# HGRN level and diagonal score matmuls issued as 64-wide diagonal blocks

A Trainium2 kernel in raw Bass, reviewed for correctness before it was run.

## The reference

~~~python
import jax, jax.numpy as jnp
from jax import lax
import numpy as np
import math
D_MODEL = 1024
BATCH = 1
SEQ = 512
DEPTH = 1
HG_HEADS = 8
HG_DK = 128
HG_DV = D_MODEL // HG_HEADS
HG_CHUNK = 64
RET_HEADS = 8
RET_DV = D_MODEL // RET_HEADS
RET_DK = RET_DV // 2
RET_CHUNK = 128
ROPE_BASE = 10000.0
EPS = 1e-6
HG_Q = HG_HEADS * HG_DK
HG_V = HG_HEADS * HG_DV
RET_Q = RET_HEADS * RET_DK
RET_V = RET_HEADS * RET_DV
SPLITS = [HG_Q, HG_Q, HG_V, HG_V, RET_Q, RET_Q, RET_V, RET_V, D_MODEL, D_MODEL]
D_IN = sum(SPLITS)
def rms_norm(x, g):
    xf = x.astype(jnp.float32)
    y = xf * lax.rsqrt(jnp.mean(xf * xf, axis=-1, keepdims=True) + EPS)
    return (y * g.astype(jnp.float32)).astype(x.dtype)
def head_rms_norm(o, g):
    H, d = o.shape[-2], o.shape[-1]
    y = o * lax.rsqrt(jnp.mean(o * o, axis=-1, keepdims=True) + EPS)
    y = y * g.astype(jnp.float32).reshape(H, d)
    return y.reshape(o.shape[0], o.shape[1], H * d)
def rotary(t, pos):
    dk = t.shape[-1]
    inv_freq = 1.0 / (ROPE_BASE ** jnp.linspace(0.0, 1.0, dk // 2, dtype=jnp.float32))
    ang = pos.astype(jnp.float32)[:, None] * inv_freq[None, :]
    cos = jnp.cos(ang)[None, :, None, :]
    sin = jnp.sin(ang)[None, :, None, :]
    t1, t2 = t[..., : dk // 2], t[..., dk // 2:]
    return jnp.concatenate([t1 * cos - t2 * sin, t1 * sin + t2 * cos], axis=-1)
def hgrn2_chunkwise(q, fpre, v, lb):
    B, L, H, dk = q.shape
    dv = v.shape[-1]
    C = HG_CHUNK
    N = L // C
    q = jax.nn.silu(q)
    lbh = lb.astype(jnp.float32).reshape(H, dk)
    f = lbh + (1.0 - lbh) * jax.nn.sigmoid(fpre)
    k = 1.0 - f
    logf = jnp.log(f)
    def to_chunks(t):
        return t.reshape(B, N, C, H, t.shape[-1]).transpose(1, 0, 3, 2, 4)
    mask = jnp.tril(jnp.ones((C, C), dtype=bool))[:, :, None]
    def step(S, inp):
        qc, kc, lfc, vc = inp
        b = jnp.cumsum(lfc, axis=2)
        inter = jnp.einsum('bhtd,bhde->bhte', qc * jnp.exp(b), S)
        diff = b[:, :, :, None, :] - b[:, :, None, :, :]
        decay = jnp.exp(jnp.where(mask, diff, -jnp.inf))
        A = jnp.einsum('bhtsd,bhsd->bhts', qc[:, :, :, None, :] * decay, kc)
        intra = jnp.einsum('bhts,bhse->bhte', A, vc)
        b_last = b[:, :, -1:, :]
        S_new = jnp.exp(b_last[:, :, 0, :])[..., None] * S + jnp.einsum(
            'bhsd,bhse->bhde', kc * jnp.exp(b_last - b), vc)
        return S_new, inter + intra
    S0 = jnp.zeros((B, H, dk, dv), jnp.float32)
    _, o = lax.scan(step, S0, (to_chunks(q), to_chunks(k), to_chunks(logf), to_chunks(v)))
    return o.transpose(1, 0, 3, 2, 4).reshape(B, L, H, dv)
def retention_chunkwise(q, k, v):
    B, L, H, dk = q.shape
    dv = v.shape[-1]
    C = RET_CHUNK
    N = L // C
    log_gamma = jnp.log(1.0 - jnp.exp2(-5.0 - jnp.arange(H, dtype=jnp.float32)))
    k = k * (dk ** -0.5)
    qc = q.reshape(B, N, C, H, dk).transpose(0, 3, 1, 2, 4)
    kc = k.reshape(B, N, C, H, dk).transpose(0, 3, 1, 2, 4)
    vc = v.reshape(B, N, C, H, dv).transpose(0, 3, 1, 2, 4)
    idx = jnp.arange(C, dtype=jnp.float32)
    rel = idx[:, None] - idx[None, :]
    Dm = jnp.where(rel >= 0, jnp.exp(log_gamma[:, None, None] * jnp.maximum(rel, 0.0)), 0.0)
    scores = jnp.einsum('bhnid,bhnjd->bhnij', qc, kc) * Dm[:, None]
    intra = jnp.einsum('bhnij,bhnje->bhnie', scores, vc)
    zeta = jnp.exp(log_gamma[:, None] * (C - 1.0 - idx))
    chunk_state = jnp.einsum('bhnjd,bhnje->bhnde', kc * zeta[:, None, :, None], vc)
    chunk_decay = jnp.exp(log_gamma * C)[None, :, None, None]
    def step(R, s):
        return chunk_decay * R + s, R
    R0 = jnp.zeros((B, H, dk, dv), jnp.float32)
    _, R_prev = lax.scan(step, R0, chunk_state.transpose(2, 0, 1, 3, 4))
    R_prev = R_prev.transpose(1, 2, 0, 3, 4)
    xi = jnp.exp(log_gamma[:, None] * (idx + 1.0))
    cross = jnp.einsum('bhnid,bhnde->bhnie', qc * xi[:, None, :, None], R_prev)
    return (intra + cross).transpose(0, 2, 3, 1, 4).reshape(B, L, H, dv)
def first_inputs(seed: int = 0) -> dict:
    key = jax.random.key(seed)
    ks = jax.random.split(key, 12)
    f32 = jnp.float32
    x = jax.random.normal(ks[0], (BATCH, SEQ, D_MODEL), f32)
    c = jax.random.normal(ks[1], (BATCH, D_MODEL), f32)
    norm_g = 1.0 + 0.05 * jax.random.normal(ks[2], (DEPTH, D_MODEL), f32)
    w_ada = 0.5 * D_MODEL ** -0.5 * jax.random.normal(ks[3], (DEPTH, D_MODEL, 3 * D_MODEL), f32)
    b_ada = 0.02 * jax.random.normal(ks[4], (DEPTH, 3 * D_MODEL), f32)
    w_in = D_MODEL ** -0.5 * jax.random.normal(ks[5], (DEPTH, D_MODEL, D_IN), f32)
    hg_lb_logits = 0.5 * jax.random.normal(ks[6], (DEPTH + 1, HG_Q), f32)
    hg_norm_g = 1.0 + 0.05 * jax.random.normal(ks[7], (DEPTH, HG_V), f32)
    ret_norm_g = 1.0 + 0.05 * jax.random.normal(ks[8], (DEPTH, RET_V), f32)
    w_out = D_MODEL ** -0.5 * jax.random.normal(ks[9], (DEPTH, D_MODEL, D_MODEL), f32)
    final_g = 1.0 + 0.05 * jax.random.normal(ks[10], (D_MODEL,), f32)
    return {"x": x, "c": c, "norm_g": norm_g, "w_ada": w_ada, "b_ada": b_ada,
            "w_in": w_in, "hg_lb_logits": hg_lb_logits, "hg_norm_g": hg_norm_g,
            "ret_norm_g": ret_norm_g, "w_out": w_out, "final_g": final_g}
def first_block(x, c, norm_g, w_ada, b_ada, w_in, hg_lb_logits, hg_norm_g, ret_norm_g, w_out, final_g):
    B, L, D = x.shape
    pos = jnp.arange(L, dtype=jnp.int32)
    lower_bounds = jnp.cumsum(jax.nn.softmax(hg_lb_logits.astype(jnp.float32), axis=0), axis=0)
    offsets = np.cumsum([0] + SPLITS)[1:-1].tolist()
    for layer in range(DEPTH):
        mod = jax.nn.silu(c) @ w_ada[layer] + b_ada[layer]
        shift, scale, gate = jnp.split(mod[:, None, :], 3, axis=-1)
        h = rms_norm(x, norm_g[layer]) * (1.0 + scale) + shift
        proj = h @ w_in[layer]
        (hq, hf, hi, hz, rq, rk, rv, rz, ga, gb) = jnp.split(proj, offsets, axis=-1)
        f32 = jnp.float32
        oA = hgrn2_chunkwise(hq.astype(f32).reshape(B, L, HG_HEADS, HG_DK),
                             hf.astype(f32).reshape(B, L, HG_HEADS, HG_DK),
                             hi.astype(f32).reshape(B, L, HG_HEADS, HG_DV),
                             lower_bounds[layer])
        uA = head_rms_norm(oA, hg_norm_g[layer]) * jax.nn.silu(hz.astype(f32))
        qB = rotary(rq.astype(f32).reshape(B, L, RET_HEADS, RET_DK), pos)
        kB = rotary(rk.astype(f32).reshape(B, L, RET_HEADS, RET_DK), pos)
        oB = retention_chunkwise(qB, kB, rv.astype(f32).reshape(B, L, RET_HEADS, RET_DV))
        uB = head_rms_norm(oB, ret_norm_g[layer]) * jax.nn.silu(rz.astype(f32))
        m = (jax.nn.sigmoid(ga.astype(f32)) * uA + jax.nn.sigmoid(gb.astype(f32)) * uB).astype(x.dtype)
        x = x + gate * (m @ w_out[layer])
    return rms_norm(x, final_g)
DEPTH_2 = 2
N_A_LAYERS = DEPTH_2 // 2
N_B_LAYERS = DEPTH_2 - N_A_LAYERS
CONV_WIDTH = 31
HEAD_DIM = 64
N_HEADS = D_MODEL // HEAD_DIM
N_KV_HEADS = N_HEADS // 4
GROUP = N_HEADS // N_KV_HEADS
WINDOW = 128
BLOCK = 128
N_BUCKETS = 32
MAX_DISTANCE = 128
D_FF = -(-8 * D_MODEL // (3 * 256)) * 256
NEG_INF = -1e30
def rmsnorm(x, g):
    xf = x.astype(jnp.float32)
    xf = xf * lax.rsqrt(jnp.mean(xf * xf, axis=-1, keepdims=True) + EPS)
    return (xf * g.astype(jnp.float32)).astype(x.dtype)
def layernorm(x, g, b):
    xf = x.astype(jnp.float32)
    mu = jnp.mean(xf, axis=-1, keepdims=True)
    var = jnp.mean(jnp.square(xf - mu), axis=-1, keepdims=True)
    y = (xf - mu) * lax.rsqrt(var + EPS) * g.astype(jnp.float32) + b.astype(jnp.float32)
    return y.astype(x.dtype)
def swiglu_ffn(x, w_up, w_down):
    gate, up = jnp.split(x @ w_up, 2, axis=-1)
    return (jax.nn.silu(gate) * up) @ w_down
def conformer_conv(x, w_pw1, b_pw1, w_dw, b_dw, ln_g, ln_b, w_pw2, b_pw2):
    a = jax.nn.glu(x @ w_pw1 + b_pw1, axis=-1)
    y = lax.conv_general_dilated(
        a, w_dw[:, None, :].astype(a.dtype), window_strides=(1,),
        padding=((CONV_WIDTH - 1, 0),),
        dimension_numbers=('NWC', 'WIO', 'NWC'),
        feature_group_count=D_MODEL) + b_dw
    y = jax.nn.silu(layernorm(y, ln_g, ln_b))
    return y @ w_pw2 + b_pw2
def t5_causal_bucket(dist):
    max_exact = N_BUCKETS // 2
    d = jnp.maximum(dist, 0)
    log_ratio = jnp.log(jnp.maximum(d, 1).astype(jnp.float32) / max_exact) / math.log(MAX_DISTANCE / max_exact)
    large = max_exact + (log_ratio * (N_BUCKETS - max_exact)).astype(jnp.int32)
    large = jnp.minimum(large, N_BUCKETS - 1)
    return jnp.where(d < max_exact, d, large)
def banded_sink_attention(q, k, v, sinks, rel_bias):
    B, S = q.shape[0], q.shape[1]
    nb = S // BLOCK
    qb = q.reshape(B, nb, BLOCK, N_KV_HEADS, GROUP, HEAD_DIM)
    kb = k.reshape(B, nb, BLOCK, N_KV_HEADS, HEAD_DIM)
    vb = v.reshape(B, nb, BLOCK, N_KV_HEADS, HEAD_DIM)
    pad = ((0, 0), (1, 0), (0, 0), (0, 0), (0, 0))
    k_band = jnp.concatenate([jnp.pad(kb, pad)[:, :-1], kb], axis=2)
    v_band = jnp.concatenate([jnp.pad(vb, pad)[:, :-1], vb], axis=2)
    s = jnp.einsum('bnqhgd,bnkhd->bnhgqk', qb, k_band,
                   preferred_element_type=jnp.float32) * (HEAD_DIM ** -0.5)
    qi = jnp.arange(BLOCK, dtype=jnp.int32)
    kj = jnp.arange(2 * BLOCK, dtype=jnp.int32)
    dist = qi[:, None] + BLOCK - kj[None, :]
    in_window = (dist >= 0) & (dist < WINDOW)
    bias = rel_bias.astype(jnp.float32)[t5_causal_bucket(dist)]
    bias = jnp.transpose(bias, (2, 0, 1)).reshape(N_KV_HEADS, GROUP, BLOCK, 2 * BLOCK)
    key_pos = (jnp.arange(nb, dtype=jnp.int32)[:, None] - 1) * BLOCK + kj[None, :]
    mask = in_window[None, :, :] & (key_pos >= 0)[:, None, :]
    s = jnp.where(mask[None, :, None, None], s + bias, NEG_INF)
    sink = sinks.astype(jnp.float32).reshape(N_KV_HEADS, GROUP, 1, 1)
    m = jnp.maximum(jnp.max(s, axis=-1, keepdims=True), sink)
    p = jnp.exp(s - m)
    probs = p / (jnp.sum(p, axis=-1, keepdims=True) + jnp.exp(sink - m))
    o = jnp.einsum('bnhgqk,bnkhd->bnqhgd', probs.astype(v.dtype), v_band)
    return o.reshape(B, S, N_HEADS * HEAD_DIM)
def second_inputs(seed: int = 0) -> dict:
    key = jax.random.key(seed)
    ks = jax.random.split(key, 24)
    f32 = jnp.float32
    D, HD, KVD = D_MODEL, N_HEADS * HEAD_DIM, N_KV_HEADS * HEAD_DIM
    nrm = lambda k, shape, scale: jax.random.normal(k, shape, f32) * scale
    gain = lambda k, shape: 1.0 + 0.05 * jax.random.normal(k, shape, f32)
    return {
        "x": jax.random.normal(ks[0], (BATCH, SEQ, D), f32),
        "norm_mix": gain(ks[1], (DEPTH_2, D)),
        "norm_ffn": gain(ks[2], (DEPTH_2, D)),
        "conv_w_pw1": nrm(ks[3], (N_A_LAYERS, D, 2 * D), D ** -0.5),
        "conv_b_pw1": nrm(ks[4], (N_A_LAYERS, 2 * D), 0.02),
        "conv_w_dw": nrm(ks[5], (N_A_LAYERS, CONV_WIDTH, D), CONV_WIDTH ** -0.5),
        "conv_b_dw": nrm(ks[6], (N_A_LAYERS, D), 0.02),
        "conv_ln_g": gain(ks[7], (N_A_LAYERS, D)),
        "conv_ln_b": nrm(ks[8], (N_A_LAYERS, D), 0.02),
        "conv_w_pw2": nrm(ks[9], (N_A_LAYERS, D, D), D ** -0.5),
        "conv_b_pw2": nrm(ks[10], (N_A_LAYERS, D), 0.02),
        "norm_kv": gain(ks[11], (D,)),
        "w_kv": nrm(ks[12], (D, 2 * KVD), D ** -0.5),
        "w_q": nrm(ks[13], (N_B_LAYERS, D, HD), D ** -0.5),
        "w_o": nrm(ks[14], (N_B_LAYERS, HD, D), HD ** -0.5),
        "sinks": nrm(ks[15], (N_B_LAYERS, N_HEADS), 0.5),
        "rel_bias": nrm(ks[16], (N_BUCKETS, N_HEADS), 0.5),
        "ffn_w_up": nrm(ks[17], (DEPTH_2, D, 2 * D_FF), D ** -0.5),
        "ffn_w_down": nrm(ks[18], (DEPTH_2, D_FF, D), D_FF ** -0.5),
        "norm_final": gain(ks[19], (D,)),
    }
def second_block(x, norm_mix, norm_ffn, conv_w_pw1, conv_b_pw1, conv_w_dw, conv_b_dw,
              conv_ln_g, conv_ln_b, conv_w_pw2, conv_b_pw2, norm_kv, w_kv, w_q, w_o,
              sinks, rel_bias, ffn_w_up, ffn_w_down, norm_final):
    B, S = x.shape[0], x.shape[1]
    h = x
    k_shared = v_shared = None
    for l in range(DEPTH_2):
        if l < N_A_LAYERS:
            i = l
            h = h + conformer_conv(rmsnorm(h, norm_mix[l]), conv_w_pw1[i], conv_b_pw1[i],
                                   conv_w_dw[i], conv_b_dw[i], conv_ln_g[i], conv_ln_b[i],
                                   conv_w_pw2[i], conv_b_pw2[i])
        else:
            if l == N_A_LAYERS:
                kv = rmsnorm(h, norm_kv) @ w_kv
                k_flat, v_flat = jnp.split(kv, 2, axis=-1)
                k_shared = k_flat.reshape(B, S, N_KV_HEADS, HEAD_DIM)
                v_shared = v_flat.reshape(B, S, N_KV_HEADS, HEAD_DIM)
            j = l - N_A_LAYERS
            q = (rmsnorm(h, norm_mix[l]) @ w_q[j]).reshape(B, S, N_HEADS, HEAD_DIM)
            attn = banded_sink_attention(q, k_shared, v_shared, sinks[j], rel_bias)
            h = h + attn @ w_o[j]
        h = h + swiglu_ffn(rmsnorm(h, norm_ffn[l]), ffn_w_up[l], ffn_w_down[l])
    return rmsnorm(h, norm_final)
def setup_inputs(seed=0):
    out = dict(first_inputs(seed))
    for name, value in second_inputs(seed + 1).items():
        if name != "x":
            out[name + "_2"] = value
    return out
def reference(
    x, c, norm_g, w_ada, b_ada, w_in, hg_lb_logits, hg_norm_g, ret_norm_g, w_out, final_g,
    norm_mix_2, norm_ffn_2, conv_w_pw1_2, conv_b_pw1_2, conv_w_dw_2, conv_b_dw_2, conv_ln_g_2,
    conv_ln_b_2, conv_w_pw2_2, conv_b_pw2_2, norm_kv_2, w_kv_2, w_q_2, w_o_2, sinks_2,
    rel_bias_2, ffn_w_up_2, ffn_w_down_2, norm_final_2,
):
    x = first_block(
        x, c, norm_g, w_ada, b_ada, w_in, hg_lb_logits, hg_norm_g, ret_norm_g, w_out, final_g,
    )
    return second_block(
        x, norm_mix_2, norm_ffn_2, conv_w_pw1_2, conv_b_pw1_2, conv_w_dw_2, conv_b_dw_2,
        conv_ln_g_2, conv_ln_b_2, conv_w_pw2_2, conv_b_pw2_2, norm_kv_2, w_kv_2, w_q_2, w_o_2,
        sinks_2, rel_bias_2, ffn_w_up_2, ffn_w_down_2, norm_final_2,
    )
_drawn_inputs = setup_inputs
def setup_inputs(seed=0):
    import zlib
    import numpy as np
    out = dict(_drawn_inputs(seed))
    spreads = {}
    factors = {'norm_g': 3.268,
     'b_ada': 3.12,
     'hg_lb_logits': 7.003,
     'hg_norm_g': 8.0,
     'ret_norm_g': 8.0,
     'conv_b_pw1_2': 3.627,
     'conv_ln_b_2': 3.868,
     'norm_kv_2': 4.274,
     'sinks_2': 8.0}
    for name, (base, spread) in spreads.items():
        noise = np.random.default_rng([zlib.crc32(name.encode()), seed]).standard_normal(out[name].shape)
        drawn = base * np.exp(spread * noise) if base else spread * noise
        out[name] = __import__('jax').numpy.asarray(drawn.astype(out[name].dtype))
    for name, factor in factors.items():
        out[name] = (out[name] * factor).astype(out[name].dtype)
    return out
~~~

## The kernel before

This version passed the check below.

Parts that the change does not touch are left out, as marked.

~~~python
from contextlib import ExitStack
import numpy as np
import concourse.bass as bass
from concourse import mybir
F32 = mybir.dt.float32
F32R = mybir.dt.float32r
I32 = mybir.dt.int32
ACT = mybir.ActivationFunctionType
ALU = mybir.AluOpType
AX_X = mybir.AxisListType.X
P = 128
T = 512
D = 1024
KC = D // P
NT = T // P
SLOTS = 4
EPS = 1e-6
HEADS = 8
PAIRS = HEADS // 2
LEVELS = 7
TINY = 1e-19
RET_DK = 64
ROT_HALF = RET_DK // 2
TAPS = 31
PAD = TAPS - 1
FF_CHUNKS = 22
FF_PARTS = (8, 8, 6)
HALF = KC // 2
TH = T // 2
PAIRED = tuple(c + h * HALF for c in range(HALF) for h in range(2))
AH = 16
KVH = 4
HD = 64
BAND = 256
REACH = 383
NEG = -1e30
ADA_CHUNKS = 2 * KC
DVE_CHUNKS = (0, 2, 3, 4)
POOL_CHUNK = 1
SHARED_CHUNK = 2
SHARED_AT = 29
PART_CHUNK = 4
PART_AT = 16
PE_FIRST = 4
PE_CONV = KC - PE_FIRST
POOL_TAPS_FROM = 6
POOL_TAPS = [(POOL_CHUNK, k) for k in range(TAPS)] + [(SHARED_CHUNK, k) for k in range(SHARED_AT, TAPS)]
TAP_BANKS = (0, 2, 3)
TAP_RUNS = (8, 10, 12, 12, 12, 12, 12)
def tap_schedule():
# ... lines 51 to 53 left out
    for upto in range(1, KC + 1):
        left = sum(stop[c] - done[c] for c in DVE_CHUNKS)
        run = []
        for _ in range(TAP_RUNS[upto - 1] if upto < KC else left):
            new = [c for c in DVE_CHUNKS if c < upto and c not in bank and c not in order]
            if new and free:
                bank[new[0]] = free.pop(0)
                last[new[0]] = -1
            c = min(bank, key=lambda c: last[c])
            run.append((c, done[c], bank[c], done[c] == stop[c] - 1))
            done[c] += 1
# ... lines 65 to 71 left out
TAP_PLAN, TAPS_END = tap_schedule()
FOLD = 4
TAP_SETS = -(-TAPS // FOLD)
GROUP = P // FOLD
SPREAD = (TAP_SETS - 1) * FOLD + T
FIRST_SETS = (PART_AT // FOLD,) + (0,) * (PE_CONV - 1)
GLU = PAD + T + 2
XB_PAD = 200
PAIR_CHUNKS = 20
GATE_CHUNKS = (8, 9)
HEAD_LOW_AFTER = {16: ((0, 0),), 17: ((0, 1),), 20: ((1, 0), (1, 1))}
LOW_ORDER = (3, 4, 5, 6, 7, 12, 10, 11) + tuple(range(13, PAIR_CHUNKS + 3))
def phase_starts():
    sizes = [("pairs", PAIRS * PAIR_CHUNKS), ("w_out", KC), ("pw1", 2 * KC), ("pw2", KC)]
    for layer in range(2):
        if layer == 1:
            sizes += [("kv", 4), ("q", KC), ("w_o", KC)]
        for part, n in enumerate(FF_PARTS):
            sizes += [(f"up{layer}{part}", 2 * n), (f"down{layer}{part}", KC)]
    at, starts = 0, {}
    for name, n in sizes:
# ... lines 93 to 96 left out
START, QUADS = phase_starts()
VEC = {}
# ... lines 99 to 105 left out
VECS = _at
CONSTS = 16 * 4
LN = "natural_log_exp_and_others"
PAIR_STEPS = 29
TURNED = (0, 2, 1, 3)
LAST_LOW = 2
# ... lines 112 to 130 left out
def program(nc, weights, ada_in, xT, x_turned, vec_in, sinks_in, rel_in, ret_tab, lvl_in, eye_in, tri_in, hot_in, ident_in, taps_in,
            rel_scratch, glu_scratch, outT):
    ctx = ExitStack()
    with ctx:
        def sb(name, shape, dt=F32, where=ctx):
            return where.enter_context(nc.sbuf_tensor(name, shape, dt))
        def sem(name):
            return ctx.enter_context(nc.semaphore(name))
# ... lines 139 to 168 left out
        tri = sb("tri", [P, T], where=first)
        lvl_mask = sb("lvl_mask", [P, LEVELS, T // 2], I32, where=first)
        eye_mask = sb("eye_mask", [P, P], I32, where=first)
        lower = sb("lower", [P, KC], where=first)
# ... lines 173 to 183 left out
        mixed = sb("mixed", [P, KC, T], where=first)
        packed = sb("packed", [P, 2, LEVELS, T // 2], where=first)
        q = sb("q", [P, 2, T], where=first)
        key = sb("key", [P, 2, T], where=first)
        cum = sb("cum", [P, 2, T], where=first)
        forget = sb("forget", [P, 2, T], where=first)
# ... lines 190 to 255 left out
        gps = ctx.enter_context(nc.psum_tensor("gps", [P, SLOTS, T], F32))
        aps = ctx.enter_context(nc.psum_tensor("aps", [P, 4, T], F32))
# ... lines 258 to 351 left out
        diff_made = sem("diff_made")
        diff_high = sem("diff_high")
        diff_low = sem("diff_low")
        first_low = sem("first_low")
        product_done = sem("product_done")
        partial_copied = sem("partial_copied")
        scaled = sem("scaled")
        block_high = sem("block_high")
        block_ready = sem("block_ready")
        mix_made = sem("mix_made")
        mix_high = sem("mix_high")
        mix_ready = sem("mix_ready")
        silu_ready = sem("silu_ready")
        ff_ready = sem("ff_ready")
        ff_hi = sem("ff_hi")
        ff_lo = sem("ff_lo")
        half_done = sem("half_done")
        half_added = sem("half_added")
        y_ready = sem("y_ready")
        out_done = sem("out_done")
        def vcol(name, c=0):
            return vec[:, VEC[name] + c:VEC[name] + c + 1]
        def vdyn(name, c):
            return vec[:, bass.ds(c + VEC[name], 1)]
        def view(ap, first, dims):
            return bass.AP(ap.tensor, ap.offset + first, [list(ap.ap[0])] + dims)
        def left(ap, level):
            size, h = P >> level, (P >> level) // 2
            return view(ap, 0, [[size, 2 * P // size], [2 * P + h, 2], [1, h]])
        def right(ap, level):
            size, h = P >> level, (P >> level) // 2
            return view(ap, h, [[size, 2 * P // size], [2 * P - h, 2], [1, h]])
        def middle(ap, level):
            size, h = P >> level, (P >> level) // 2
            return view(ap, h - 1, [[size, 2 * P // size], [2 * P + 1, 2], [0, h]])
        def close(ap, level):
            return ap.rearrange("p (n e h) -> p n e h", e=2, h=(P >> level) // 2)
        spreads = [spread_part] + [spread[:, m] for m in range(PE_CONV - 1)]
        def by_tile(t):
            return t.rearrange("p (g t) -> p g t", t=P)
        small = by_tile(lnv)
        rows_of = bass.AP(aps.ap().tensor, aps.ap().offset, [list(aps.ap().ap[0]), [T + P, NT], [1, P]])
        products = [hbuf[:, 0, :], hbuf[:, 1, :], hbuf[:, 2, :], sq[:, 0, :], sq[:, 1, :]]
        LEVEL_BANKS = ((0, 1), (2, 3), (4, 5), (6,))
        PREP_SPLIT = 2
        RMS_MIX, RMS_FIRST, RMS_LN, RMS_FF0, RMS_ATTN, RMS_FF1, RMS_LAST = range(7)
        SUMS = {}
        USED = {}
        for n in range(7):
            SUMS[n] = SUMS.get(n - 1, 0) + (KC if n == RMS_LN else 1)
            USED[n] = USED.get(n - 1, 0) + (KC - 2 if n - 1 in (RMS_FIRST, RMS_FF0, RMS_ATTN, RMS_FF1) else 0)
        FIRST_SQUARES = [sq[:, 0, :], sq[:, 1, :]] + [hbuf[:, n, :] for n in range(4)]
        HALVES = (slice(0, TH), slice(TH, T))
        LAST_ROWS = [(c, HALVES[0]) for c in range(KC - 2)] + [(c, slice(0, T)) for c in range(KC - 2, KC)] + [(c, HALVES[1]) for c in range(KC - 2)]
        LAST_BANKS = (gps[:, 3, 0:TH], gps[:, 0, TH:])
        X_MIX, X_CONV_IN, X_PW2, X_KV, X_Q = range(5)
        UP_SUM, UP_ROW, GATE_ROW = ((aps[:, 2, 0:TH], gps[:, 2, 0:TH]), (aps[:, 3, 0:TH], gps[:, 3, 0:TH]), (gps[:, 0, :], gps[:, 1, :]))
        UP_ROWS = (aps[:, 2:4, 0:TH], gps[:, 2:4, 0:TH])
        NORM_BANK = gps[:, 1, :]
        MIX_BANKS, BLOCK_BANKS = aps[:, 0:2, :], aps[:, 2:4, :]
        MIX_T2, MIX_T3, MIX_T1, MIX_T4 = (MIX_BANKS[:, n // 2, n % 2 * TH:(n % 2 + 1) * TH] for n in range(4))
        SQUARES = [sq[:, 0, :], sq[:, 1, :]] + [squares[:, n, :] for n in range(5)] + [hbuf[:, 0, :]]
        def staged(f):
            return gps[:, 0:2, :] if f % FF_CHUNKS == 0 else aps[:, 0:2, :]
        def block_bank(c):
            return hbuf[:, 2, :] if c == KC - 2 else BLOCK_BANKS[:, c % 2, :]
        def halves(ap):
            return ap.rearrange("p (a t) -> p a t", a=2)
        def blocks_of(w, s, sums=None):
            a, b = w[:, 2 * s, :], w[:, 2 * s + 1, :]
            made = {} if sums is None else {f"sum{n}": sums[:, s, at, :] for at, n in enumerate((1, 2, 4))}
            return {"w11": a[:, 0:T], "w12": a[:, T:], "diff": b[:, 0:T], "w22": b[:, T:], **made}
        def ff_parts(layer):
            for part, n in enumerate(FF_PARTS):
                yield part, n, layer * FF_CHUNKS + sum(FF_PARTS[:part]), START[f"up{layer}{part}"], START[f"down{layer}{part}"]
        U_LV = (0, 15)
        U_KEYS = 7
        U_SC = (8, 9)
        U_STATE = 10
        U_AV = ((11, 12), (22, 23))
        U_NORM = ((13, 14), (24, 25))
        USES = (7, 7, 6, 6)
        block = ctx.enter_context(nc.Block())
        @block.sync
        def _(sp):
            def load(I, j):
                sp.dma_start(w_raw[:, j, :], weights[bass.ds(I * SLOTS + j, 1)].rearrange("a p c -> p (a c)"))\
                  .then_inc(raw_in[j], 16)
            for c in range(2):
                k = slice(c * KC // 2, (c + 1) * KC // 2)
                sp.dma_start(x0[:, k, :], x_turned.rearrange("(k p) t -> p k t", p=P)[:, k, :]).then_inc(x_in[c], 16)
            for c in range(KC):
# ... lines 444 to 447 left out
            load(0, 3)
            sp.dma_start(lvl_mask[:], lvl_in.rearrange("p (l c) -> p l c", l=LEVELS)).then_inc(consts_in, 16)
            sp.dma_start(eye_mask[:], eye_in).then_inc(consts_in, 16)
            sp.dma_start(tri[:], tri_in).then_inc(consts_in, 16)
# ... lines 452 to 483 left out
            def ffn(layer):
                for part, n, f0, up, down in ff_parts(layer):
                    loads(up, up + 1)
                    for m in range(n // 2):
# ... lines 488 to 498 left out
        def _(pool):
            TT = nc.gpsimd.tensor_tensor
# ... lines 501 to 578 left out
            def ffn(layer):
                for part, n, f0, up, down in ff_parts(layer):
                    first = 0
                    if part == 0:
                        norm = RMS_FF1 if layer else RMS_FF0
                        add_squares(norm, 1, 5)
# ... lines 585 to 597 left out
        def _(act):
# ... lines 599 to 652 left out
            with act.Fori(0, PAIRS) as p:
# ... lines 654 to 661 left out
                def decays(e):
                    act.wait_ge(exps_ready, p * 2 + (e + 1))
                    nc.scalar.activation(packed[:], packed[:], ACT.Exp)
                    nc.scalar.activation(hbuf[:, 0, :], hbuf[:, 0, :], ACT.Exp)
                    nc.scalar.activation(hbuf[:, 1, :], cum[:, e, :], ACT.Exp).then_inc(decay_ready, 1)
# ... lines 667 to 941 left out
            def ffn(layer, hidden, norm, n_next, gain=None, dst=None):
# ... lines 943 to 948 left out
                def first_copy(f, I, s):
                    act.wait_ge(evicted[s], I + 1)
                    copied(f, 1, GATE_ROW[s][:, 0:TH], UP_ROW[s])
                for part, n, f0, up, down in ff_parts(layer):
                    for k in range(n):
                        f, I, s = f0 + k, up + k // 2, k % 2
# ... lines 955 to 960 left out
                        if k > 0:
                            silu(f - 1, up + (k - 1) // 2, 1 - s)
                        first = part == 0 and k == 0
                        if not (part == 0 and k < 2):
                            first_copy(f, I, s)
                        if more and not first:
# ... lines 967 to 987 left out
                    hidden_high(f, k, s)
                    if part < len(FF_PARTS) - 1:
                        for c in range(KC - 3):
                            ahead(down + c // SLOTS, c % SLOTS)
# ... lines 992 to 999 left out
            I = START["kv"]
# ... lines 1001 to 1056 left out
        def _(dve):
            own = Steps(dve, dve_own)
            TT, TS, STT = nc.vector.tensor_tensor, nc.vector.tensor_scalar, nc.vector.scalar_tensor_tensor
# ... lines 1060 to 1140 left out
            with dve.Fori(0, PAIRS) as p:
# ... lines 1142 to 1162 left out
                def decayed(e, inside=None):
# ... lines 1164 to 1170 left out
                    for level in range(LEVELS):
                        k_part = close(packed[:, 0, level, :], level)
                        last = TT(k_part, k_part, left(ke, level), ALU.mult)
                        if level in (PREP_SPLIT - 1, LEVELS - 1):
                            last.then_inc(prep_done, 1)
                    TT(k_far[:, :, :], ke[:, 0:3 * P].rearrange("p (t s) -> p t s", s=P),
# ... lines 1177 to 1194 left out
                def near_levels(e):
                    u = U_LV[e]
                    for n, levels in enumerate(LEVEL_BANKS):
                        b = bank(u + n)
                        dve.sem_inc(passed, 1)
                        for m, level in enumerate(levels):
                            ins = nc.vector.copy_predicated(right(at_near[:], level), close(lvl_mask[:, level, :], level),
                                                            close(b[:, m * T // 2:(m + 1) * T // 2], level))
                            if m < len(levels) - 1:
                                own.done(ins)
# ... lines 1205 to 1235 left out
                own.wait()
                own.done(TS(key[:], forget[:], -1.0, 1.0, ALU.mult, ALU.add))
                TS(forget[:], forget[:], TINY, None, ALU.max).then_inc(f_ready, 1)
                for e in range(2):
# ... lines 1240 to 1538 left out
            def ffn(layer, hidden_hi, hidden_lo, norm, n_next, build=None):
# ... lines 1540 to 1548 left out
                def hidden_low(f, k, s):
                    dve.wait_ge(ff_hi, f + 1)
                    TT(halves(hidden_lo[:, k, :]), UP_ROWS[s], halves(hidden_hi[:, k, :]).bitcast(F32), ALU.subtract).then_inc(ff_lo, 1)
                    if s == 1:
                        for j in (2, 3):
                            dve.sem_inc(evicted[j], 1)
                for part, n, f0, up, down in ff_parts(layer):
                    for k in range(n):
                        f, I, s = f0 + k, up + k // 2, k % 2
                        if k > 0:
                            gate_and_up(f - 1, up + (k - 1) // 2, 1 - s)
                        if part == 0 and k == 0:
                            dve.wait_ge(sq_used, USED[norm] + KC - 2)
                        if k + 1 < n:
# ... lines 1563 to 1571 left out
                    hidden_low(f, k, s)
                    if part < len(FF_PARTS) - 1:
                        f, I = f + 1, down + KC // SLOTS
                        for c in range(KC):
# ... lines 1576 to 1593 left out
            dve.wait_ge(bias_in, 16)
            def queries(c):
                STT(qT[:, c % 2, :], full(START["q"] + c // SLOTS, c % SLOTS), -HD ** -0.5, rstd[:], ALU.mult, ALU.mult)\
                    .then_inc(evicted[c % SLOTS], 1)
            def attention_min(c):
                for e in range(2):
                    hh = 2 * c + e
                    dve.wait_ge(s_full, hh + 1)
                    for n in range(NT):
                        k = slice(P if n == 0 else 0, BAND)
                        o = (n % 2) * BAND
                        nc.vector.tensor_tensor_reduce(
# ... lines 1606 to 1620 left out
            for c in range(2):
                queries(c)
            for c in range(KC):
                attention_min(c)
# ... lines 1625 to 1627 left out
                if c + 2 < KC:
                    dve.wait_ge(s_full, 2 * c + 2)
                    queries(c + 2)
            attention_low(KC - 1)
            residual_mix(1, "w_o", RMS_FF1, xa_mix)
# ... lines 1633 to 1642 left out
        def _(pe):
# ... lines 1644 to 1646 left out
            def ready(I, j):
                pe.wait_ge(lo_ready[j], I + 2)
                pe.wait_ge(evicted[j], I + 1)
            def dense(I, j, x, blocks=KC, operand=None, part=None):
                k0, k1 = part or (0, blocks)
                if k0 == 0:
                    ready(I, j)
                for k in range(k0, k1):
                    if operand is not None:
                        operand(k)
                    w = slice(k * P, (k + 1) * P)
                    mm(gps[:, j, :], w_hi[:, j, w], x[0][:, k, :], start=k == 0, stop=False)
                    mm(gps[:, j, :], w_hi[:, j, w], x[1][:, k, :], start=False, stop=False)
                    last = mm(gps[:, j, :], w_lo[:, j, w], x[0][:, k, :], start=False, stop=k == blocks - 1)
                if k1 == blocks:
                    last.then_inc(tile_done[j], 1)
            def lead_block(I, slots):
# ... lines 1664 to 1669 left out
            def dense_behind(I, slots, x, high, low):
                for j in slots:
                    for k in range(1, KC):
                        if j == slots[0]:
                            high(k)
                        w = slice(k * P, (k + 1) * P)
                        mm(gps[:, j, :], w_hi[:, j, w], x[0][:, k, :], start=False, stop=False)
                        mm(gps[:, j, :], w_lo[:, j, w], x[0][:, k, :], start=False, stop=False)
# ... lines 1678 to 1683 left out
            def dense_abreast(I, x, high, low):
                for j in range(SLOTS):
                    ready(I, j)
                for k in range(KC):
                    high(k)
                    w = slice(k * P, (k + 1) * P)
                    for j in range(SLOTS):
                        mm(gps[:, j, :], w_hi[:, j, w], x[0][:, k, :], start=k == 0, stop=False)
# ... lines 1692 to 1698 left out
            def dense_tokens(I, j, x):
                ready(I, j)
                ready(I, j + 1)
                for t in range(NT):
                    tok = slice(t * P, (t + 1) * P)
                    out = gps[:, j + t // 2, 2 * (t % 2) * P:2 * (t % 2 + 1) * P]
                    for k in range(KC):
                        w = slice(k * P, (k + 1) * P)
                        wh, wl = w_hi[:, j:j + 2, w], w_lo[:, j:j + 2, w]
                        mm(out, x[0][:, k, tok], wh, start=k == 0, stop=False)
# ... lines 1709 to 1714 left out
            def sum_running(n, double=False, columns=False, bank=aps[:, 0, :], last_square=sq[:, (KC - 1) % 2, :]):
# ... lines 1716 to 1722 left out
                if columns:
                    for t in range(NT):
                        tok = slice(t * P, (t + 1) * P)
                        mm(aps[:, 2, t:t + 1], lnv[:, tok], ones[:, 0:1], start=True, stop=False)
                        last = mm(aps[:, 2, t:t + 1], sq[:, 1, tok], ones[:, 0:1], start=False, stop=True)
# ... lines 1728 to 1740 left out
            mm(aps[:, 0, :], ones[:], FIRST_SQUARES[(KC - 1) % len(FIRST_SQUARES)], start=False, stop=True).then_inc(sum_done, 1)
            def shift_sums(c):
                bank = shift_banks[c % len(shift_banks)]
                pe.wait_ge(ada_loaded[c], 16)
                if c == 2:
                    pe.wait_ge(rstd_ready, RMS_MIX + 1)
                if c >= len(shift_banks):
                    pe.wait_ge(xh_ready, c - len(shift_banks) + 1)
                for k in range(KC):
                    g = k % FOLD
                    last = mm(bank[g * GROUP:(g + 1) * GROUP, 0:P], c_cols[:, k, 0:GROUP], ada_w[:, 2 * c + 1, k * P:(k + 1) * P],
                              start=k < FOLD, stop=k >= KC - FOLD)
                last.then_inc(shift_parts, 1)
            def shift(c):
                pe.wait_ge(shift_copied, c + 1)
                mm(shift_banks[c % len(shift_banks)][:, P:P + 1], shift_rows[:, c % 2, :], fold_col[:], start=True, stop=True).then_inc(shift_full, 1)
            def opening(c, k0, k1):
                dense(START["pairs"], c, xa, operand=x_wait(X_MIX) if c == 0 else None, part=(k0, k1))
            shift_sums(0)
            shift(0)
            shift_sums(1)
            shift(1)
            opening(0, 0, 1)
            done = [1, 0, 0]
            for k in range(2, KC):
                shift_sums(k)
                opening(0, k - 1, k)
                shift(k)
                opening(1, done[1], k)
                done[1] = k
                if k >= 4:
                    opening(2, done[2], k - 1 if k < KC - 1 else k)
                    done[2] = k - 1 if k < KC - 1 else k
            for c in range(3):
                opening(c, KC - 1, KC)
            def pair(p):
                def at(c):
                    return p * (PAIR_CHUNKS // SLOTS) + (START["pairs"] + c // SLOTS)
                def feature(c, k0=0, k1=KC):
                    dense(at(c), c % SLOTS, xa, part=(k0, k1))
                def bank(u):
                    pe.wait_ge(taken[u % 4], p * USES[u % 4] + (u // 4 + 1))
                    return aps[:, u % 4, :]
                def was_taken(u):
                    pe.wait_ge(taken[u % 4], p * USES[u % 4] + (u // 4 + 2))
                def hgrn_levels(e):
                    u = U_LV[e]
                    for n, levels in enumerate(LEVEL_BANKS):
                        if n < 2:
                            pe.wait_ge(prep_done, p * 6 + (3 * e + n + 1))
                        b = bank(u + n)
                        for m, level in enumerate(levels):
                            for a in range(2):
                                tiles = slice(a * P, (a + 1) * P)
                                o = m * T // 2 + a * P
                                last = mm(b[:, o:o + P], packed[:, 0, level, tiles], packed[:, 1, level, tiles],
                                          start=True, stop=True)
                        last.then_inc(bank_full[(u + n) % 4], 1)
                def hgrn_rest(e):
                    u = U_LV[e] + len(LEVEL_BANKS)
                    b = bank(u)
                    for t in range(NT):
                        s = slice(t * P, (t + 1) * P)
                        last = mm(b[:, s], key[:, e, s], q[:, e, s], start=True, stop=True)
                    last.then_inc(bank_full[u % 4], 1)
                    pe.wait_ge(prep_done, p * 6 + (3 * e + 3))
                    turn_keys(u + 1, [k_far[:, n, :] for n in range(3)])
                def turn_keys(u, tiles):
                    b = bank(u)
                    for n, src in enumerate(tiles):
                        last = nc.tensor.transpose(b[:, n * P:(n + 1) * P], src, ident[:])
                    last.then_inc(bank_full[u % 4], 1)
                def values(slot, e, r):
                    return val[:, slot, r, e * P:(e + 1) * P]
                def hgrn_states(e):
                    u = U_LV[e] + 6
                    was_taken(u - 1)
                    for n in range(2):
                        pe.wait_ge(evicted[(4 + n) % SLOTS], at(4 + n) + 2)
                    b = bank(u)
                    for s in range(3):
                        last = mm(b[:, s * P:(s + 1) * P], k_far_tok[:, s, :], values(s, e, 0), start=True, stop=True)
                    last.then_inc(bank_full[u % 4], 1)
                def ret_keys():
                    pe.wait_ge(rot_ready, p * 2 + 2)
                    turn_keys(U_KEYS, [rqk[:, 1, n * P:(n + 1) * P] for n in range(3)])
                def ret_scores():
                    b = [bank(u) for u in U_SC]
                    for s in range(NT):
                        tok = slice(s * P, (s + 1) * P)
                        for e in range(2):
                            rows = slice(e * RET_DK, (e + 1) * RET_DK)
                            last = mm(b[e][:, tok], rqk[rows, 1, tok], rqk[rows, 0, tok], start=True, stop=True)
                            if s == NT - 1:
                                last.then_inc(bank_full[U_SC[e] % 4], 1)
                def ret_states():
                    was_taken(U_KEYS)
                    for n in range(2):
                        pe.wait_ge(evicted[(10 + n) % SLOTS], at(10 + n) + 2)
                    b = bank(U_STATE)
                    for s in range(3):
                        for e in range(2):
                            rows = slice(e * RET_DK, (e + 1) * RET_DK)
                            last = mm(b[rows, s * P:(s + 1) * P], rk_tok[:, s, rows], values(s, e, 1), start=True, stop=True)
                    last.then_inc(bank_full[U_STATE % 4], 1)
                def attend(e, r):
                    u = U_AV[e][r]
                    was_taken(U_LV[e] + 4 if r == 0 else U_SC[e])
                    b = bank(u)
                    for s in range(NT):
                        tok = slice(s * P, (s + 1) * P)
                        within = at_near[:, tok] if r == 0 else at_r[:, e, tok]
                        mm(b[:, tok], values(s, e, r), within, start=s == 0, stop=False)
                    was_taken(U_LV[e] + 6 if r == 0 else U_STATE)
                    for n in range(1, NT):
                        s = TURNED[n]
                        tok = slice(s * P, (s + 1) * P)
                        if r == 0:
                            last = mm(b[:, tok], state[:, n - 1, :], q_far[:, e, s - 1, :], start=False, stop=n == NT - 1)
                        else:
                            rows = slice(e * RET_DK, (e + 1) * RET_DK)
                            last = mm(b[:, tok], ret_state[rows, n - 1, :], rqk[rows, 0, tok], start=False, stop=n == NT - 1)
                    last.then_inc(bank_full[u % 4], 1)
# ... lines 1864 to 1910 left out
            with pe.Fori(1, PAIRS) as p:
                pair(p)
            def layer(phase, x, blocks=KC, operand=None, first=0):
                for c in range(first, KC):
                    dense(START[phase] + c // SLOTS, c % SLOTS, x, blocks, operand if c == 0 else None)
            def layer_then(phase, quads, x, operand, between):
                I = START[phase]
# ... lines 1918 to 1925 left out
            dense_behind(START["w_out"], (0, 1), xa, lambda k: pe.wait_ge(m_hi, k + 1), lambda k: pe.wait_ge(m_lo, k + 1))
            dense(START["w_out"], 2, xa, part=(1, KC))
            layer("w_out", xa, first=3)
            pe.wait_ge(hot_in_sem, 32)
# ... lines 1930 to 1939 left out
            def to_rows(src):
                for g in range(NT):
                    rows = slice(g * GROUP, (g + 1) * GROUP)
                    ins = mm(aps[:, g, g * P:(g + 1) * P], fold[rows, :], src[rows, :], start=True, stop=True)
                return ins
# ... lines 1945 to 1990 left out
            def up_pair(f, I, s, x_mix, lead=None):
# ... lines 1992 to 2000 left out
                def product(name, out, start=False, k0=0, k1=HALF):
                    more = {} if start else {"skip_group_check": True}
                    for k in range(k0, k1):
                        if lead is not None:
                            input_made(name, k)
                        w = slice(k * P, (k + 1) * P)
                        mm(out, highs[s][name][:, w], x[name][:, k, 0, :], start=start and k == 0, stop=not start, **more)
                        mm(out, highs[s][name][:, w], x[name][:, k, 1, :], start=False, stop=not start, **more)
# ... lines 2009 to 2039 left out
            def ffn(layer_n, norm, x_mix, hidden):
                for part, n, f0, up, down in ff_parts(layer_n):
                    first = 0
                    if part == 0:
                        up_pair(f0, up, 0, x_mix, lead=layer_n)
                        pe.wait_ge(evicted[1], up + 1)
# ... lines 2046 to 2051 left out
                    ready_k = lambda k: pe.wait_ge(ff_lo, f0 + k + 3)
                    if part < len(FF_PARTS) - 1:
                        with pe.Fori(0, KC // SLOTS) as i:
                            for j in range(SLOTS):
                                dense(i + down, j, hidden, n, ready_k if j == 0 else None)
                    else:
                        for k0, k1 in ((0, n - 1), (n - 1, n)):
                            for j in range(2):
                                dense(down, j, hidden, n, ready_k if j == 0 else None, part=(k0, k1))
                        for c in range(2, KC - layer_n):
                            dense(down + c // SLOTS, c % SLOTS, hidden, n)
            ffn(0, RMS_FF0, xb_mix, xa)
            I = START["kv"]
# ... lines 2065 to 2069 left out
            def band_scores(c):
# ... lines 2071 to 2073 left out
                for n in range(NT):
                    k0 = max(n - 1, 0) * P
                    o = (n % 2) * BAND + (P if n == 0 else 0)
                    for e in range(2):
                        rows = slice(e * HD, (e + 1) * HD)
                        last = mm(aps[:, 2 * e + n // 2, o:(n % 2 + 1) * BAND], qT[rows, c % 2, n * P:(n + 1) * P],
                                  kT[rows, c // 4, k0:(n + 1) * P], start=True, stop=True)
# ... lines 2081 to 2089 left out
            def band_values(c):
                pe.wait_ge(pt_ready, 2 * c + 2)
                for n in range(NT):
                    tiles = [(n, 0)] if n == 0 else [(n - 1, 2 * n - 1), (n, 2 * n)]
                    for m, (kb, x) in enumerate(tiles):
                        for e in range(2):
                            g = 2 * (c // 4) + e
                            last = mm(gps[e * HD:(e + 1) * HD, c % SLOTS, n * P:(n + 1) * P], vtok[:, kb, g * HD:(g + 1) * HD],
                                      pT[:, e, x, :], start=m == 0, stop=m == len(tiles) - 1)
                last.then_inc(o_full, 1)
            def queries(c, k0=0, k1=KC):
                if k0 == 0 and c >= SLOTS:
                    pe.wait_ge(o_lo, c - SLOTS + 1)
                dense(START["q"] + c // SLOTS, c % SLOTS, xa, operand=x_wait(X_Q) if c == 0 else None, part=(k0, k1))
            def out_part(j, k0, k1):
                if k0 == 0:
                    pe.wait_ge(o_lo, SLOTS + j + 1)
                dense(START["w_o"], j, xb, operand=lambda k: pe.wait_ge(o_lo, k + 1), part=(k0, k1))
            for c in range(2):
                queries(c)
            for c in range(KC - 2):
                band_scores(c)
                if c >= 1:
                    band_values(c - 1)
                k0, k1 = (6, 7) if c == 0 else (5, 6)
                queries(c + 2, 0, k0)
                band_probs(c, 0)
                queries(c + 2, k0, k1)
                band_probs(c, 1)
                queries(c + 2, k1, KC)
            c = KC - 2
            band_scores(c)
# ... lines 2122 to 2141 left out
            ffn(1, RMS_FF1, xa_mix, xb)
            def last_half(I, h, k0, k1, blocks=FF_PARTS[-1]):
                for k in range(k0, k1):
                    w = slice(k * P, (k + 1) * P)
                    mm(LAST_BANKS[h], w_hi[:, 3, w], xb_hi[:, k, HALVES[h]], start=k == 0, stop=False)
                    mm(LAST_BANKS[h], w_hi[:, 3, w], xb_lo[:, k, HALVES[h]], start=False, stop=False)
                    last = mm(LAST_BANKS[h], w_lo[:, 3, w], xb_hi[:, k, HALVES[h]], start=False, stop=k == blocks - 1)
                if k1 == blocks:
                    last.then_inc(half_done, 1)
            def sum_before(h):
# ... lines 2152 to 2156 left out
            I = START[f"down1{len(FF_PARTS) - 1}"] + 1
# ... lines 2158 to 2166 left out
def chunk(w):
    blocks = w.shape[0] // P
    out = np.zeros((P, KC * P), np.float32)
    out[:, :blocks * P] = w.reshape(blocks, P, P).transpose(1, 0, 2).reshape(P, blocks * P)
    return out
def head_order():
# ... lines 2173 to 2214 left out
def tap_sets(w_dw):
    taps = np.zeros((FOLD * TAP_SETS, D), np.float32)
    taps[:TAPS] = w_dw
    taps = taps[:, PE_FIRST * P:].reshape(TAP_SETS, FOLD, PE_CONV, FOLD, GROUP)
    packed = taps.transpose(1, 4, 2, 3, 0).reshape(P, PE_CONV * FOLD * TAP_SETS)
    return np.concatenate([packed, np.tile(np.eye(GROUP, dtype=np.float32), (FOLD, 1))], 1)
def token_order():
    tiles = np.arange(T).reshape(NT, P)
    return np.concatenate([tiles[0], tiles[2], tiles[1][::-1], tiles[3][::-1]])
def shape_constants():
    lin = np.linspace(0.0, 1.0, RET_DK // 2, dtype=np.float32)
    inv = (np.float32(1.0) / np.power(np.float32(10000.0), lin)).astype(np.float32)
    ang = (np.arange(T, dtype=np.float32)[:, None] * inv[None, :]).astype(np.float32)
    cos, sin = (np.tile(f(ang.astype(np.float64)).T, (2, 1)) for f in (np.cos, np.sin))
# ... lines 2229 to 2231 left out
    for h in range(HEADS):
        rows = slice((h % 2) * RET_DK, (h % 2 + 1) * RET_DK)
        gamma = 1.0 - 2.0 ** (-5.0 - h)
        tab[h // 2, rows, 0], tab[h // 2, rows, 1] = cos * gamma ** t, sin * gamma ** t
        back = gamma ** (-t) * RET_DK ** -0.5
        tab[h // 2, rows, 2], tab[h // 2, rows, 3] = cos * back, sin * back
    lvl = np.zeros((P, LEVELS, T // 2), np.int32)
    for level in range(LEVELS):
        size, h = P >> level, (P >> level) // 2
        mask = np.zeros((P, 2 * P // size, 2, h), np.int32)
        for n in range(2 * P // size):
            at = n * size % P
            mask[at:at + h, n, 0] = 1
            mask[at + h:at + size, n, 1] = 1
        lvl[:, level] = mask.reshape(P, -1)
    upper = (np.arange(P)[None, :] >= np.arange(P)[:, None]).astype(np.float32)
    tri = np.concatenate([upper, upper, upper.T, upper.T], 1)
# ... lines 2249 to 2261 left out
def kernel(**inputs):
# ... lines 2263 to 2286 left out
    aps = {k: nc.dram_tensor(f"{k}_dram", v.shape, mybir.dt.from_np(v.dtype), kind="ExternalInput").ap()
           for k, v in arrays.items()}
    scratch = nc.dram_tensor("rel_scratch_dram", (AH, P, REACH + 1), F32, kind="Internal").ap()
    outT = nc.dram_tensor("outT_dram", (D, T), F32, kind="ExternalOutput").ap()
    glu_scratch = nc.dram_tensor("glu_scratch_dram", (PE_CONV, P, GLU), F32, kind="Internal").ap()
# ... lines 2292 to 2295 left out
~~~

## The change

The HGRN part scores keys against queries with 128x128 matmuls per packed tile, although the level masks and the eye mask only ever keep entries inside the two 64x64 diagonal blocks. The change adds a helper `blocks` that issues only those diagonal blocks, with sizes in `LEVEL_BLOCK` and `EYE_BLOCK`, and uses it in `hgrn_levels` and `hgrn_rest`. Each block has half of the output partitions, so the two halves occupy different column strips of the PE array. The unneeded cross products are no longer computed.

~~~diff
--- before.py
+++ after.py
@@ -393,8 +393,10 @@
         rows_of = bass.AP(aps.ap().tensor, aps.ap().offset, [list(aps.ap().ap[0]), [T + P, NT], [1, P]])
         products = [hbuf[:, 0, :], hbuf[:, 1, :], hbuf[:, 2, :], sq[:, 0, :], sq[:, 1, :]]
         LEVEL_BANKS = ((0, 1), (2, 3), (4, 5), (6,))
         PREP_SPLIT = 2
+        LEVEL_BLOCK = [P // 2] * LEVELS
+        EYE_BLOCK = P // 2
         RMS_MIX, RMS_FIRST, RMS_LN, RMS_FF0, RMS_ATTN, RMS_FF1, RMS_LAST = range(7)
         SUMS = {}
         USED = {}
         for n in range(7):
@@ -1782,8 +1784,13 @@
                     pe.wait_ge(taken[u % 4], p * USES[u % 4] + (u // 4 + 1))
                     return aps[:, u % 4, :]
                 def was_taken(u):
                     pe.wait_ge(taken[u % 4], p * USES[u % 4] + (u // 4 + 2))
+                def blocks(b, at, keys, queries, size):
+                    for g in range(P // size):
+                        part = slice(g * size, (g + 1) * size)
+                        last = mm(b[part, at + g * size:at + (g + 1) * size], keys[:, part], queries[:, part], start=True, stop=True)
+                    return last
                 def hgrn_levels(e):
                     u = U_LV[e]
                     for n, levels in enumerate(LEVEL_BANKS):
                         if n < 2:
@@ -1792,17 +1799,16 @@
                         for m, level in enumerate(levels):
                             for a in range(2):
                                 tiles = slice(a * P, (a + 1) * P)
                                 o = m * T // 2 + a * P
-                                last = mm(b[:, o:o + P], packed[:, 0, level, tiles], packed[:, 1, level, tiles],
-                                          start=True, stop=True)
+                                last = blocks(b, o, packed[:, 0, level, tiles], packed[:, 1, level, tiles], LEVEL_BLOCK[level])
                         last.then_inc(bank_full[(u + n) % 4], 1)
                 def hgrn_rest(e):
                     u = U_LV[e] + len(LEVEL_BANKS)
                     b = bank(u)
                     for t in range(NT):
                         s = slice(t * P, (t + 1) * P)
-                        last = mm(b[:, s], key[:, e, s], q[:, e, s], start=True, stop=True)
+                        last = blocks(b, t * P, key[:, e, s], q[:, e, s], EYE_BLOCK)
                     last.then_inc(bank_full[u % 4], 1)
                     pe.wait_ge(prep_done, p * 6 + (3 * e + 3))
                     turn_keys(u + 1, [k_far[:, n, :] for n in range(3)])
                 def turn_keys(u, tiles):
~~~

## The check

The check is the build for the chip, then a run in the instruction-level simulator with its race detector on. The run must end, and the outputs must be finite and agree with the reference within bounds. The ways it can end:

A. it passes
B. a data race: two accesses to the same memory (SBUF, PSUM or DRAM) that nothing orders, a PSUM bank conflict among them
C. a semaphore race: a wait that different increments can meet, or an increment or clear that is not ordered with a wait and can change what the wait sees
D. deadlock or hang: instructions wait on each other for ever, whether the build finds the cycle, the simulator stops, or the run times out
E. NaN or inf turns up in an output or on the way
F. wrong values: finite, but they differ from the reference by more than the check allows
G. a read of memory that was never written or still holds another tile's data, or an access out of bounds
H. the build refuses the kernel: no space, an operand or instruction that the hardware rules do not allow, or a check of the builder such as low-precision accumulation
I. the chip stops the program with an error

## The review, before the run

**Are the skipped blocks really unused?** `left` and `right` pack each level as `(n e h)`. `e=0` comes from the forward tiles and `e=1` from the reversed tiles `2 * P` columns on.
- Level 0 has h=64. `mask[at:at + h, n, 0]` keeps rows 0–63 against packed columns 0–63, and `mask[at + h:at + size, n, 1]` keeps rows 64–127 against columns 64–127. Those are exactly the two blocks `b[part, at + g * size:at + (g + 1) * size]`.
- Level 1 has size 64, h=32 and `at` 0 or 64, so its kept squares nest inside the same blocks. Levels 2 to 6 nest further.
- The rest bank serves same-token scores, which lie on the diagonal.

No kept entry is lost. K stays 128, so each kept sum is unchanged.

**Operand rules.** The output starts at partition 0 or 64 with M=64, and lhsT is `[128, 64]`. `ret_states` (`b[rows, ...]` with `rk_tok[:, s, rows]`) and `band_values` already use this shape. Nothing starts at partition 96. Slicing the AP again with `keys[:, part]` is ordinary. The `at` parameter shadows the function `at` only inside `blocks`, which never calls it.

**PSUM written-bits.** Each block is its own group, `start=True, stop=True`. By the Trainium skill's page "PSUM — Partial Sum Buffer", a start clears bits, not data, over the bank and the quadrants written. No partial sum is open there, so nothing is lost.

**Semaphores.** `blocks` returns its last matmul, and `last.then_inc(bank_full[...], 1)` still fires once per bank. `taken`, `prep_done` and `USES=(7,7,6,6)` are untouched. One increment on the last of several column-strip matmuls is what `ret_states` and `band_values` do already. The skill's page "TensorE: Matmul & The Clock Gate" says matmuls complete in program order.

**Races.** DVE reads the same bytes as before: `close(b[:, m * T // 2:(m + 1) * T // 2], level)`. PE still waits on `taken` in `bank(u)` before writing. The last writer of a stale off-diagonal byte is an earlier use of that bank, before the matmul whose increment releases DVE. No new unordered pair appears.

**Least trusted place: off-diagonal PSUM in the first pair.** `copy_predicated` still reads all 128 partitions of each level region, and half of each 128-column tile is no longer written.
- Levels for e=0 are u=0..3, the first use of banks 0–3 in the pair.
- Bank 0 was filled by the first sum of squares (`mm(aps[:, 0, :], ones[:], ...)`), so levels 0 and 1, and the rest bank u=4, find finite stale data.
- Banks 1–3 have no visible full write before pair 0. If they serve as `shift_banks`, only columns 0:129 were written.
- So levels 2–6 of e=0 in trip 0 probably read NaN fill at unselected positions.
- For e=1 the banks have been covered: bank 0 by u=8, bank 1 by u=9, bank 2 by u=14, bank 3 by u=11. Later pairs inherit finite data.

What protects the result is that the consumer is a select. Where `lvl_mask` is 0, `at_near` keeps its old value, so NaN is not multiplied or added into anything. `eye_mask` is I32, like `lvl_mask`, which points to the same predicated use for the rest bank; that consumer is in the lines left out. Only a check that rejects NaN in an instruction's input, or an arithmetic predicate, would turn this into a failure. The known simulator behaviour is a NaN fill, not a refusal of every never-written PSUM byte.

**Other points.** The extra matmuls number 18 per head and 36 per pair, with no new waits, so no cycle can form. No new memory is allocated.

Chances: A 64%, B 3%, C 1%, D 2%, E 13%, F 3%, G 11%, H 3%, I 0%.

Forecast: A

## The result

The version read memory that it had not written, or went out of bounds.

~~~text
RuntimeError: Attempt to read data for psum tensor aps (id: 2) accessed memory that's partially uninitialized
~~~

## The repair

A later version passed the same check. Against the failing version:

~~~diff
--- before.py
+++ after.py
@@ -1779,41 +1779,42 @@
                 def at(c):
                     return p * (PAIR_CHUNKS // SLOTS) + (START["pairs"] + c // SLOTS)
                 def feature(c, k0=0, k1=KC):
                     dense(at(c), c % SLOTS, xa, part=(k0, k1))
                 def bank(u):
                     pe.wait_ge(taken[u % 4], p * USES[u % 4] + (u // 4 + 1))
                     return aps[:, u % 4, :]
                 def was_taken(u):
                     pe.wait_ge(taken[u % 4], p * USES[u % 4] + (u // 4 + 2))
-                def blocks(b, at, keys, queries, size):
+                def blocks(e, b, at, keys, queries, size):
+                    size = P if isinstance(p, int) and e == 0 else size
                     for g in range(P // size):
                         part = slice(g * size, (g + 1) * size)
                         last = mm(b[part, at + g * size:at + (g + 1) * size], keys[:, part], queries[:, part], start=True, stop=True)
                     return last
                 def hgrn_levels(e):
                     u = U_LV[e]
                     for n, levels in enumerate(LEVEL_BANKS):
                         if n < 2:
                             pe.wait_ge(prep_done, p * 6 + (3 * e + n + 1))
                         b = bank(u + n)
                         for m, level in enumerate(levels):
                             for a in range(2):
                                 tiles = slice(a * P, (a + 1) * P)
                                 o = m * T // 2 + a * P
-                                last = blocks(b, o, packed[:, 0, level, tiles], packed[:, 1, level, tiles], LEVEL_BLOCK[level])
+                                last = blocks(e, b, o, packed[:, 0, level, tiles], packed[:, 1, level, tiles], LEVEL_BLOCK[level])
                         last.then_inc(bank_full[(u + n) % 4], 1)
                 def hgrn_rest(e):
                     u = U_LV[e] + len(LEVEL_BANKS)
                     b = bank(u)
                     for t in range(NT):
                         s = slice(t * P, (t + 1) * P)
-                        last = blocks(b, t * P, key[:, e, s], q[:, e, s], EYE_BLOCK)
+                        last = blocks(e, b, t * P, key[:, e, s], q[:, e, s], EYE_BLOCK)
                     last.then_inc(bank_full[u % 4], 1)
                     pe.wait_ge(prep_done, p * 6 + (3 * e + 3))
                     turn_keys(u + 1, [k_far[:, n, :] for n in range(3)])
                 def turn_keys(u, tiles):
                     b = bank(u)
                     for n, src in enumerate(tiles):
                         last = nc.tensor.transpose(b[:, n * P:(n + 1) * P], src, ident[:])
                     last.then_inc(bank_full[u % 4], 1)
                 def values(slot, e, r):
~~~

## Why

**The fault.** Before the change, each level tile was one full matmul, `mm(b[:, o:o + P], ...)`, which wrote 128 partitions by 128 columns. The new `blocks` helper with size `P // 2` writes only `b[part, at + g * size:at + (g + 1) * size]` for g = 0 and 1. That is two 64x64 squares, 8192 of 16384 elements, so half of every tile is no longer written.

The reader did not shrink. In `near_levels`, DVE still passes `close(b[:, m * T // 2:(m + 1) * T // 2], level)` to `copy_predicated`: all 128 partitions by 256 columns. `lvl_mask` decides what is stored, but the data operand still covers the whole region.

**Where stale bytes do not help.** In this simulator, a `copy_predicated` can read a half-written tile only if something earlier wrote the remaining bytes that its operand covers.

- For e=0, `U_LV[0]` is 0, so the four level groups use u = 0 to 3, which are banks 0 to 3 of `aps`.
- Bank 0 was written across all 512 columns by the first sum of squares, `mm(aps[:, 0, :], ones[:], ...)`.
- The lines shown give no full write of banks 1 to 3 before the first pair. The contents of `shift_banks` are left out. If a bank is among them, the shown shift matmuls cover at most its columns 0:129.

In the first pair, the e=0 read of levels 2 and 3 in bank 1 therefore, as far as the lines shown go, meets written diagonal squares beside bytes never written. This fits "accessed memory that's partially uninitialized" on `aps`. Bank 1 as the first refused read is an inference, because the message names neither bank nor instruction.

**Why later uses are covered.** For e=1, `U_LV[1]` is 15, so its level groups use u = 15 to 18, banks 3, 0, 1 and 2. By then:

- bank 3 was filled by `attend` at u = 11;
- banks 0 and 1 were filled by `ret_scores` at u = 8 and 9;
- bank 2 had columns 0:384 written by `ret_states` at u = 10, and the single level 6 needs only 0:256.

Later pairs find the same banks already written.

**The repair.** The line that matters is `size = P if isinstance(p, int) and e == 0 else size`. For e=0 of a pair built with a plain integer, it restores full 128x128 products, so every element the level reads take has been written. The visible loop `with pe.Fori(1, PAIRS) as p:` starts at 1. The first pair is therefore presumably built separately as `pair(0)`, in lines left out. In the loop, p is a loop value and the 64-wide blocks remain.

The new `e` parameter and the two altered call sites only carry that choice. The full size also applies to `hgrn_rest`, which uses u = 4, bank 0. The first sum had already filled that bank, so nothing shown requires it there.

**Cure or silence.** The bytes are really written now, so the read of unwritten memory is gone. The other passes still read off-diagonal leftovers from earlier uses. Those are defined values at positions where `lvl_mask` is 0. The passing run shows that this is accepted and that the result holds.

**Not settled.** The exact instruction refused is not shown, nor is the `eye_mask` consumer. No run shows what the failing version would have computed without the check.

## On a chip

By the code, probably no harm to the numbers: `lvl_mask` is 0 at every unwritten position, so `copy_predicated` should not store those bytes; the `eye_mask` consumer is not shown. The Trainium skill's page "PSUM — Partial Sum Buffer" says that PSUM data persists from earlier kernels and reads 0.0 in a fresh process, and lists no error for such a read. No chip run is shown.

## The review in hindsight

The review found the cause and chose another letter. It named "off-diagonal PSUM in the first pair", saw no full write of banks 1 to 3 in the lines shown, and limited the exposure to e=0 of the first trip, which is the case the repair singles out.

The step that went wrong was "The known simulator behaviour is a NaN fill, not a refusal of every never-written PSUM byte." That the simulator would let a partly written operand through was assumed, not checked. The review also leaned on "the consumer is a select". A select guards which values are stored; it does not narrow the operand.

The operand `close(b[:, m * T // 2:(m + 1) * T // 2], level)` spans 128 by 256 elements, and the new matmuls write half of them. The review had both facts, and had seen no full write of banks 1 to 3. Together they describe a read of memory that nothing shown had written, which is case G whether or not the values are used. It gave G 11% and A 64%.

## What to carry to other kernels

When a producer is trimmed to the part that a mask keeps, compare the bytes written with the whole access pattern of the reader, not with the elements that the mask selects. Check the first use of each PSUM bank separately, because later uses may be covered only by leftovers from earlier work. In this simulator, a read of partly unwritten PSUM stopped the run, and by the code that read was most likely a predicated copy whose mask would discard those bytes.
